# A change to a kernel

A Trainium2 kernel in raw Bass. Each change is traced through the code before it is run; then its result is given, and at the end why.

## The inputs

From the reference program:

~~~python
D_MODEL = 2048
BATCH = 1
SEQ = 256
DEPTH = 2
CHUNK = 64
NORM_EPS = 1e-6
MLSTM_HEADS = 4
MLSTM_DQK = 128
MLSTM_DV = 256
GATE_SOFTCAP = 15.0
RET_HEADS = 4
RET_DK = 256
RET_DV = 256
ROPE_BASE = 10000.0
GDN_QK_HEADS = 16
GDN_V_HEADS = 32
GDN_DK = 128
GDN_DV = 128
CONV_WIDTH = 4
D_FF = -(-8 * D_MODEL // (3 * 256)) * 256
MLSTM_QK_W = MLSTM_HEADS * MLSTM_DQK
MLSTM_V_W = MLSTM_HEADS * MLSTM_DV
RET_QK_W = RET_HEADS * RET_DK
RET_V_W = RET_HEADS * RET_DV
L0_SPLITS = [MLSTM_QK_W, MLSTM_QK_W, MLSTM_V_W, MLSTM_V_W, 2 * MLSTM_HEADS,
             RET_QK_W, RET_QK_W, RET_V_W, RET_V_W]
L0_IN_W = sum(L0_SPLITS)
L0_MIX_W = MLSTM_V_W + RET_V_W
GDN_QK_W = GDN_QK_HEADS * GDN_DK
GDN_V_W = GDN_V_HEADS * GDN_DV
GDN_CONV_C = 2 * GDN_QK_W + GDN_V_W
L1_SPLITS = [GDN_CONV_C, GDN_V_W, GDN_V_HEADS, GDN_V_HEADS]
L1_IN_W = sum(L1_SPLITS)
kernel_name = 'hybrid_mlstm_retention_gdn_trunk'
_drawn_inputs = setup_inputs
def setup_inputs(seed: int = 0) -> dict:
    key = jax.random.key(seed)
    ks = jax.random.split(key, 32)
    f32 = jnp.float32
    def dense(k, fan_in, fan_out):
        return jax.random.normal(k, (fan_in, fan_out), f32) * (fan_in ** -0.5)
    def gain(k, n):
        return 1.0 + 0.02 * jax.random.normal(k, (n,), f32)
    x = jax.random.normal(ks[0], (BATCH, SEQ, D_MODEL), f32)
    positions = jnp.broadcast_to(jnp.arange(SEQ, dtype=jnp.int32)[None, :], (BATCH, SEQ))
    i_bias = 0.1 * jax.random.normal(ks[1], (MLSTM_HEADS,), f32)
    f_bias = jnp.linspace(3.0, 6.0, MLSTM_HEADS, dtype=f32) + 0.1 * jax.random.normal(ks[2], (MLSTM_HEADS,), f32)
    dt = jnp.exp(jax.random.uniform(ks[3], (GDN_V_HEADS,), f32, minval=math.log(1e-3), maxval=math.log(1e-1)))
    return {
        'x': x,
        'positions': positions,
        'l0_norm_mix': gain(ks[4], D_MODEL),
        'l0_w_in': dense(ks[5], D_MODEL, L0_IN_W),
        'l0_gate_bias': jnp.concatenate([i_bias, f_bias]),
        'l0_mlstm_norm': gain(ks[6], MLSTM_V_W),
        'l0_w_out': dense(ks[7], L0_MIX_W, D_MODEL),
        'l0_norm_ffn': gain(ks[8], D_MODEL),
        'l0_w_gate': dense(ks[9], D_MODEL, D_FF),
        'l0_w_up': dense(ks[10], D_MODEL, D_FF),
        'l0_w_down': dense(ks[11], D_FF, D_MODEL),
        'l1_norm_mix': gain(ks[12], D_MODEL),
        'l1_w_in': dense(ks[13], D_MODEL, L1_IN_W),
        'l1_conv_w': jax.random.normal(ks[14], (CONV_WIDTH, GDN_CONV_C), f32) * (CONV_WIDTH ** -0.5),
        'l1_a_log': jnp.log(jax.random.uniform(ks[15], (GDN_V_HEADS,), f32, minval=1.0, maxval=16.0)),
        'l1_dt_bias': dt + jnp.log(-jnp.expm1(-dt)),
        'l1_gdn_norm': gain(ks[16], GDN_DV),
        'l1_w_out': dense(ks[17], GDN_V_W, D_MODEL),
        'l1_norm_ffn': gain(ks[18], D_MODEL),
        'l1_w_gate': dense(ks[19], D_MODEL, D_FF),
        'l1_w_up': dense(ks[20], D_MODEL, D_FF),
        'l1_w_down': dense(ks[21], D_FF, D_MODEL),
        'final_norm': gain(ks[22], D_MODEL),
    }
def setup_inputs(seed=0):
    import zlib
    import numpy as np
    out = dict(_drawn_inputs(seed))
    spreads = {}
    factors = {'l0_mlstm_norm': 6.029,
     'l0_norm_ffn': 3.506,
     'l1_norm_mix': 3.893,
     'l1_gdn_norm': 6.219,
     'l1_norm_ffn': 14.561,
     'final_norm': 8.017}
    for name, (base, spread) in spreads.items():
        noise = np.random.default_rng([zlib.crc32(name.encode()), seed]).standard_normal(out[name].shape)
        drawn = base * np.exp(spread * noise) if base else spread * noise
        out[name] = __import__('jax').numpy.asarray(drawn.astype(out[name].dtype))
    for name, factor in factors.items():
        out[name] = (out[name] * factor).astype(out[name].dtype)
    return out
~~~

## The kernel

This version passes the check below. Parts that the changes do not touch are left out, as marked.

~~~python
from contextlib import ExitStack
import numpy as np
import concourse.bass as bass
from concourse import mybir
F32 = mybir.dt.float32
F32R = mybir.dt.float32r
I32 = mybir.dt.int32
ALU = mybir.AluOpType
ACT = mybir.ActivationFunctionType
AX = mybir.AxisListType
P = 128
SEQ, D = 256, 2048
M = SEQ // P
KT = D // P
FF = -(-8 * D // (3 * 256)) * 256
FKT = FF // P
NB = 512
EPS = 1e-6
SLOTS = 4
MH, MDQK, MDV = 4, 128, 256
RH, RD = 4, 256
QKH, VH, GD = 16, 32, 128
CW = 4
ROUNDS = 4
LEAF = 32
HQ, HV = QKH // ROUNDS, VH // ROUNDS
# ... lines 27 to 36 left out
HALF = P // 2
# ... lines 38 to 40 left out
CONST_AT = {}
# ... lines 42 to 46 left out
def shape_constants():
    a, b = np.arange(P)[:, None], np.arange(P)[None, :]
    c = np.zeros((P, CONST_W), np.float32)
    def put(name, v):
        lo, hi = CONST_AT[name]
# ... lines 52 to 60 left out
    i, half = np.arange(LEAF)[None, :, None], np.arange(LEAF // 2)[None, None, :]
# ... lines 62 to 75 left out
UNIT0, BLOCK0, UPB = {}, {}, {}
# ... lines 77 to 81 left out
UNIT_END, BLOCK_END = _u, _b
# ... lines 83 to 125 left out
def build(nc, A, out):
    with ExitStack() as ctx:
        def sb(name, shape, dt=F32):
            return ctx.enter_context(nc.sbuf_tensor(name, shape, dt))
        def sem(name):
            return ctx.enter_context(nc.semaphore(name))
# ... lines 132 to 134 left out
        whi = sb("whi", [P, SLOTS, 2 * NB], F32R)
        wlo = sb("wlo", [P, SLOTS, 2 * NB], F32R)
        x = sb("x", [P, M, D])
        xs = sb("xs", [P, M, NB])
# ... lines 139 to 143 left out
        ssq = sb("ssq", [P, M, 4])
        mean = sb("mean", [P, M])
        rms = sb("rms", [P, M])
        rstd = sb("rstd", [P, M])
        epsc = sb("epsc", [P, 2])
# ... lines 149 to 195 left out
        A_ = at(64 * KB, [P, M, HV, P])
# ... lines 197 to 222 left out
        fgain = nc.alloc_sbuf_tensor_at("fgain", [P, D], F32, offset=hT_at)
        assert arena_end <= nc.sbuf_usable_end, (arena_end, nc.sbuf_usable_end)
        acc = [ctx.enter_context(nc.psum_tensor(f"acc{i}", [P, M, NB], F32)) for i in range(2)]
        aux = [ctx.enter_context(nc.psum_tensor(f"aux{i}", [P, 2 * NB], F32)) for i in range(2)]
# ... lines 227 to 229 left out
        raw_in = [sem(f"raw_in{i}") for i in range(SLOTS)]
        hi_done = sem("hi_done")
        lo_done = sem("lo_done")
        unit_used = sem("unit_used")
        acc_read = [sem(f"acc_read{i}") for i in range(2)]
# ... lines 235 to 238 left out
        xs_copied = sem("xs_copied")
        xt_ready = sem("xt_ready")
        xhi_done = sem("xhi_done")
        first_sq = sem("first_sq")
        first_hi = sem("first_hi")
        xlo_done = sem("xlo_done")
# ... lines 245 to 289 left out
        end_dve = sem("end_dve")
        o_sq = sem("o_sq")
        o_mean = sem("o_mean")
        o_root = sem("o_root")
        o_normed = sem("o_normed")
        o_stored = sem("o_stored")
        o_loaded = [sem(f"o_loaded{r}") for r in range(ROUNDS - 1)]
        gated = sem("gated")
# ... lines 298 to 304 stand in the diff
        def col_block(w, col):
            return w.rearrange("(k p) n -> p k n", p=P)[:, :, bass.ds(col, NB)]
        NORM_OF = {"out0": 1, "dn0": 2, "out1": 3, "dn1": 4}
        def l0_slots(mixer, w, slots=L0_SLOTS):
            if w in slots:
                next(mixer)
        def rounds(gdn, u):
            for r in range(ROUNDS):
                if FIRST_SLOT <= u - ROUND_AT[r] < ROUND_SLOTS:
                    gdn(r, u - ROUND_AT[r])
        tokens = lambda c: slice(c * P, (c + 1) * P)
        head = lambda h: slice(h * P, (h + 1) * P)
        flat = lambda t: t.rearrange("p a b -> p (a b)")
        quarter = lambda b: slice(b * LEAF, (b + 1) * LEAF)
        small = lambda slot, a, n: gate_t[:, slot, a:a + n]
        of_round = lambda slot, r, c: gate_t[:, slot, 32 * c + HV * r:32 * c + HV * r + HV]
# ... lines 321 to 324 left out
        def _(sp):
            def unit(w, u, j, col):
                sp.wait_ge(lo_done, u - (SLOTS - 1))
                sp.dma_start(wraw[:, j % SLOTS, :].rearrange("p (k n) -> p k n", k=2),
                             col_block(w, col)[:, 2 * j:2 * j + 2, :]).then_inc(raw_in[j % SLOTS], 16)
            def first_unit(w, col, j):
                sp.dma_start(wraw[:, j, :].rearrange("p (k n) -> p k n", k=2),
                             col_block(w, col)[:, 2 * j:2 * j + 2, :]).then_inc(raw_in[j], 16)
            def phase(name, n_body, lo, hi, cols, tiles=range(64)):
                upb = UPB[name]
                with sp.Fori(lo, hi) as i:
                    for b, (wt, col) in enumerate(cols(i)):
                        for j in range(upb):
                            u = UNIT0[name] + (i * n_body + b) * upb + j
                            sp.wait_ge(lo_done, u - (SLOTS - 1))
# ... lines 340 to 345 left out
            sp.dma_start(const[:, 0:P], A["shape_constants"][:, 0:P]).then_inc(first_in, 16)
            sp.dma_start(gains[:], A["gains"].rearrange("p (n k) -> p n k", n=4)).then_inc(first_in, 16)
# ... lines 348 to 361 left out
            sp.dma_start(const[:, P:], A["shape_constants"][:, P:]).then_inc(consts_in, 16)
# ... lines 363 to 366 left out
            sp.dma_start(mnorm[:], A["l0_mlstm_norm"].rearrange("(a n) -> a n", a=1).to_broadcast([P, MH * MDV])
                         ).then_inc(consts_in, 16)
            gate_columns(w0, L0_GATES, 0)
            for j in range(6, 2 * UPB["l0a"]):
                unit(w0, j, j % UPB["l0a"], L0_COLS[j // UPB["l0a"]])
            phase("l0a", 2, 1, 2, lambda i: [(w0, i * 2 * NB + L0_COLS[b]) for b in range(2)])
            phase("l0b", 2, 0, 1, lambda i: [(w0, i * 2 * NB + L0_COLS[4 + b]) for b in range(2)])
            for n in range(4):
                for b in range(2):
                    for j in range(UPB["l0c"]):
                        unit(w0, UNIT0["l0c"] + (2 * n + b) * UPB["l0c"] + j, j, L0_COLS[6 + 2 * n + b])
# ... lines 378 to 382 left out
            for b, col in enumerate(l1_cols):
                if b == 1:
                    sp.wait_ge(unit_used, UNIT0["l1"])
                    gate_columns(w1, L1_GATES, 1)
                    sp.dma_start(gnorm[:], A["l1_gdn_norm"].rearrange("(n a) -> n a", a=1)).then_inc(l1_const, 16)
                    sp.dma_start(conv_w[:], A["conv"].rearrange("p (c w) -> p c w", w=CW)).then_inc(l1_const, 16)
                    for n, g in enumerate(("l1_a_log", "l1_dt_bias")):
                        sp.dma_start(gate_t[:, 8, 32 * n:32 * n + 32], A[g].rearrange("(a n) -> a n", a=1).to_broadcast([P, 32])
                                     ).then_inc(l1_const, 16)
                for j in range(UPB["l1"]):
                    unit(w1, UNIT0["l1"] + b * UPB["l1"] + j, j, col)
            phase("out1", 2, 0, 2, lambda i: [(A["l1_w_out"], i * 2 * NB + b * NB) for b in range(2)], OUT1_W)
            phase("gu1", 2, 0, FF // NB, lambda i: [(A["l1_w_gate"], i * NB), (A["l1_w_up"], i * NB)])
            down1 = lambda i: [(A["l1_w_down"], i * 2 * NB + b * NB) for b in range(2)]
            phase("dn1", 2, 0, 1, down1)
            sp.wait_ge(unit_used, UNIT0["dn1"])
# ... lines 399 to 410 stand in the diff
                with pool.Fori(0, 2) as i:
                    for b in range(2):
                        pool.wait_ge(acc_read[b], i + (BLOCK0[name] // 2 + 1))
                        nc.gpsimd.tensor_copy(x[:, :, bass.ds(i * 2 * NB + b * NB, NB)], xs[:]).then_inc(xs_copied, 1)
            def sums_of(r, c):
                at = VH * c + HV * r
                return sums_dram[at:at + HV, :].rearrange("(a h) n -> a (h n)", a=1).to_broadcast([P, HV * P])
            def decay_rows(r):
                for c in range(M):
                    pool.dma_start(EA[:, c].rearrange("p h n -> p (h n)"), sums_of(r, c)).then_inc(ea_loaded, 16)
                for c in range(M):
                    pool.wait_ge(ea_loaded, 16 * D_AT(r, M - 1))
                    nc.gpsimd.tensor_tensor(EA[:, c], C["neg"][:, 0:P].unsqueeze(1).to_broadcast([P, HV, P]), EA[:, c], ALU.subtract
                                            ).then_inc(ea_masked, 1)
            def decay_columns(r):
# ... lines 426 to 429 left out
                for c in range(M):
                    pool.wait_ge(et_loaded, 16 * D_AT(r, M - 1))
                    nc.gpsimd.tensor_tensor(ET[:, c], C["neg_t"].unsqueeze(1).to_broadcast([P, HV, P]), ET[:, c], ALU.add
# ... lines 433 to 465 left out
            for n in range(3):
                pool.wait_ge(acc_read[n % 2], BLOCK0["dn1"] // 2 + n // 2 + 1)
                nc.gpsimd.tensor_copy(x[:, :, n * NB:(n + 1) * NB], xs[:]).then_inc(xs_copied, 1)
        @block.tensor
        def _(pe):
            def hi_products(pair, k, hi, lo, slot, kk, first):
                wh = whi[:, slot, kk * NB:(kk + 1) * NB]
                for m in range(M):
                    tok = slice(m * P, (m + 1) * P)
                    nc.tensor.matmul(pair[m], hi[:, k, tok], wh, start=first, stop=False)
                    nc.tensor.matmul(pair[m], lo[:, k, tok], wh, start=False, stop=False)
            def lo_products(pair, k, k_last, hi, slot, kk):
                wl = wlo[:, slot, kk * NB:(kk + 1) * NB]
                for m in range(M):
                    mm = nc.tensor.matmul(pair[m], hi[:, k, m * P:(m + 1) * P], wl, start=False, stop=k_last)
                return mm
            def gemm_block(name, base_u, base_b, hi, lo, slot0, parity, midway=None, fresh=False, between=None, tiles=range(64)):
                upb = UPB[name]
                if not fresh:
                    pe.wait_ge(acc_read[parity], base_b)
                for j in range(upb):
                    pair = [acc[parity][:, m, :] for m in range(M)]
                    slot = (slot0 + j) % SLOTS
                    pe.wait_ge(hi_done, base_u + (j + 1))
                    for kk in range(2):
                        hi_products(pair, tiles[2 * j] + kk, hi, lo, slot, kk, j == 0 and kk == 0)
                    pe.wait_ge(lo_done, base_u + (j + 1))
                    for kk in range(2):
                        mm = lo_products(pair, tiles[2 * j] + kk, 2 * j + kk == 2 * upb - 1, hi, slot, kk)
                    mm.then_inc(unit_used, 1)
                    if j == 3 and midway is not None:
# ... lines 497 to 502 stand in the diff
                o = aux4[2][0:w, 0:SEQ]
                for k in range(KT):
                    w_hi, w_lo = (g[layer][:, k * w:(k + 1) * w] for g in (gw_hi, gw_lo))
                    nc.tensor.matmul(o, w_hi, hT_hi[:, k, :], start=k == 0, stop=False)
                    nc.tensor.matmul(o, w_lo, hT_hi[:, k, :], start=False, stop=False)
                    mm = nc.tensor.matmul(o, w_hi, hT_lo[:, k, :], start=False, stop=k == KT - 1)
                mm.then_inc(gw_used, 1)
            def gate_transposes(layer):
                pe.wait_ge(gates_out, layer + 1)
                w = GW[layer]
                for m in range(M):
                    mm = nc.tensor.transpose(aux4[2 + m][:, 0:w], gates_T[layer][0:w, m * P:(m + 1) * P], ident[0:w, 0:w])
                mm.then_inc(gates_tr, 1)
            def transposes(src, dst, n):
                for t in range(n):
                    for m in range(M):
                        mm = nc.tensor.transpose(dst[:, t * SEQ + m * P:t * SEQ + (m + 1) * P],
                                                 src(m, t), ident)
                return mm
            def body(name, i, n_body, hi, lo, midways, fresh=(), between=None, tiles=range(64)):
                for b in range(n_body):
                    upb = UPB[name]
                    gemm_block(name, i * (n_body * upb) + (UNIT0[name] + b * upb),
                               i * (n_body // 2) + (BLOCK0[name] + b) // 2, hi, lo, b * upb, b % 2,
                               midways[b], b in fresh, between, tiles)
            xs_tile = lambda m, t: xs[:, m, t * P:(t + 1) * P]
            prod_tile = lambda m, t: prod[:, m, t * P:(t + 1) * P]
            def residual_phase(name, hi, lo, transposed, tiles=range(64), last_f=None, between=None):
                done = 4 * (NORM_OF[name] - 1)
                def xt(i, b):
                    def f():
                        pe.wait_ge(acc_read[1 - b], i + (BLOCK0[name] // 2 + b))
                        pe.wait_ge(xlo_done, i * 2 + (done + b + 3))
# ... lines 536 to 545 stand in the diff
                        pe.wait_ge(acc_read[1], BLOCK0[name] // 2 + 2)
                        transposes(xs_tile, aux[0], 4).then_inc(xt_ready, 1)
                    if w == 5:
                        pe.wait_ge(xlo_done, 4 * (NORM_OF[name] + 1))
                return between
            def ffn(name, after, n0):
                def tr(i):
                    def f():
                        pe.wait_ge(acc_read[1], i + BLOCK0[name] // 2)
# ... lines 555 to 558 left out
                body(name, 0, 2, hT_hi, hT_lo, [None, None], between=last_x_block(after))
                body(name, 1, 2, hT_hi, hT_lo, [tr(1), None])
                with pe.Fori(2, FF // NB) as i:
                    body(name, i, 2, hT_hi, hT_lo, [tr(i), None])
# ... lines 563 to 565 left out
            def projected(blocks):
                for b in range(2):
                    pe.wait_ge(acc_read[b], blocks // 2)
            def l0_mixer():
                pe.wait_ge(consts_in, 16 * 4)
                for i in range(2 * M):
                    yield
                    l0(f"rot{i}_mul")
                    for t in range(2 * RH):
                        mm = nc.tensor.transpose(aux[i % 2][:, t * P:(t + 1) * P], rot[:, t // 2, t % 2, :], ident)
                    mm.then_inc(l0_step, 1)
# ... lines 577 to 580 left out
                for dst, col in ((aux[0], QM), (aux[1], KM)):
                    mm = transposes(lambda m, t: pr[:, m, col + t * P:col + (t + 1) * P], dst, MH)
                mm.then_inc(l0_step, 1)
                for h in range(RH):
# ... lines 585 to 589 left out
                    for d in range(2):
                        mm = nc.tensor.matmul(aux4[0][:, SEQ:3 * P], krT[:, 2 * h + d, P:], qrT[:, 2 * h + d, P:],
                                              start=d == 0, stop=d == 1)
                    mm.then_inc(l0_step, 1)
# ... lines 594 to 608 left out
                for h in range(MH):
# ... lines 610 to 616 left out
                    for i in range(3):
                        mm = nc.tensor.transpose(aux4[0][:, i * P:(i + 1) * P], d_sb[:, i * P:(i + 1) * P], ident)
                    mm.then_inc(l0_step, 1)
# ... lines 620 to 645 left out
                nc.tensor.matmul(aux4[3][:, 0:64], C["after"], la, start=True, stop=True).then_inc(gate_step, 1)
            def gdn(r, s):
                def conv_transposes(b, to):
                    pe.wait_ge(acc_read[b % 2], (BLOCK0["l1"] + 4 * r + b) // 2 + 1)
                    transposes(lambda m, t: qkv[:, m, b * NB + t * P:b * NB + (t + 1) * P], to, 4).then_inc(conv_tr, 1)
                def token_major(b, to):
                    pe.wait_ge(conv_silu, TOK_AT(r, b))
                    for m in range(M):
                        for t in range(4):
                            mm = nc.tensor.transpose(to[:, m * NB + t * P:m * NB + (t + 1) * P],
                                                     conv_out[b][:, t, tokens(m)], ident)
                    mm.then_inc(tok_tr, 1)
                def products(first, to):
                    for c in range(M):
                        for h in range(HQ):
                            mm = nc.tensor.matmul(to[:, head(HQ * c + h)], qkT[:, 4 + h, tokens(c)], qkT[:, first + h, tokens(c)],
                                                  start=True, stop=True)
                    mm.then_inc(gram, 1)
                def per_head(to, left, right):
                    for h in range(HV):
                        mm = nc.tensor.matmul(to[:, head(h)], left(h), right(h), start=True, stop=True)
                    return mm
                def quarters(to, left, right):
                    for h in range(HV):
                        mm = nc.tensor.matmul(to[0:HALF, h * HALF:(h + 1) * HALF], left(h), right(h), start=True, stop=True)
                    mm.then_inc(lev_psum, 1)
                def level_q(c, to):
                    for h in range(HV):
                        for b in (0, 2):
                            mm = nc.tensor.matmul(to[quarter(b), h * LEAF:(h + 1) * LEAF], A_[quarter(b + 1), c, h, quarter(b)],
                                                  TT[quarter(b + 1), c, h, quarter(b + 1)], start=True, stop=True)
                    mm.then_inc(lev_psum, 1)
                def level_t(c, to):
                    for h in range(HV):
# ... lines 680 to 682 left out
                        mm = nc.tensor.matmul(to[quarter(1), h * LEAF:(h + 1) * LEAF], Q32[quarter(0), c, h, :],
                                              T[quarter(0), c, h, quarter(0)], start=True, stop=True)
                    mm.then_inc(lev_psum, 1)
# ... lines 686 to 713 left out
                if s == 24:
                    pe.wait_ge(gram_mask, GRAM_AT(r, "kk"))
# ... lines 716 to 766 left out
            def first_transposes(n):
                pe.wait_ge(x_in[n], 16)
                if n >= 2:
                    pe.wait_ge(xlo_done, n - 1)
                transposes(lambda m, t: x[:, m, n * NB + t * P:n * NB + (t + 1) * P], first_xt[n], 4).then_inc(xt_ready, 1)
            def first_blocks(w):
                if w in (0, 2):
                    first_transposes(2 + w // 2)
                if w in (1, 3, 5):
                    pe.wait_ge(xlo_done, (w + 3) // 2)
            first_transposes(0)
            first_transposes(1)
            pe.wait_ge(xlo_done, 1)
# ... lines 780 to 787 left out
            body("l0c", 0, 8, hT_hi, hT_lo, [None] * 8, between=lambda w: l0_slots(mixer, w + 16))
# ... lines 789 to 793 left out
            residual_phase("out0", mixT_hi, mixT_lo, True, between=last_heads)
            last_f = ffn("gu0", "out0", 0)
            residual_phase("dn0", fT_hi, fT_lo, True, last_f=last_f[0], between=last_f[1])
            last_x = last_x_block("dn0")
# ... lines 798 to 804 left out
            def between_l1(w):
# ... lines 806 to 808 left out
                if w == GATES_AT + 4:
                    gate_transposes(1)
                if w == GATES_AT + 10:
                    gdn_gates()
                rounds(gdn, w)
                if w in O_SLOTS:
                    if w == O_SLOTS[0]:
                        pe.wait_ge(o_normed, ROUNDS)
# ... lines 817 to 823 stand in the diff
            residual_phase("out1", oT_hi, oT_lo, True, OUT1_O, between=last_round)
            last_f = ffn("gu1", "out1", FF // NB)
            residual_phase("dn1", fT_hi, fT_lo, False, last_f=last_f[0], between=last_f[1])
        @block.scalar
        def _(act):
            def body(name, i, n_body, hook):
                upb = UPB[name]
                for b in range(n_body):
                    for j in range(upb):
                        w = b * upb + j
                        s = w % SLOTS
                        act.wait_ge(raw_in[s], i * (n_body * upb // SLOTS * 16) + 16 * ((UNIT0[name] + w) // SLOTS + 1))
                        if not (isinstance(i, int) and i * n_body * upb + UNIT0[name] + w < SLOTS):
                            act.wait_ge(unit_used, i * (n_body * upb) + (UNIT0[name] + w - SLOTS + 1))
                        nc.scalar.activation(whi[:, s, :], wraw[:, s, :], ACT.Copy).then_inc(hi_done, 1)
                        hook(i, b, j)
            def gate_hi(layer):
                act.wait_ge(gw_in, 16 * (layer + 1))
                nc.scalar.activation(gw_hi[layer][:], gw_raw[layer][:], ACT.Copy).then_inc(gw_hi_done, 1)
            def gates_copy(layer):
                act.wait_ge(gw_used, layer + 1)
                w = GW[layer]
                nc.scalar.activation(gates_T[layer][0:w, :], aux4[2][0:w, 0:SEQ], ACT.Copy).then_inc(gates_out, 1)
            def copy_out(name, n, parity, dst, func=ACT.Copy):
                act.wait_ge(unit_used, n * UPB[name] + (UNIT0[name] + UPB[name]))
                for m in range(M):
                    a = nc.scalar.activation(dst(m), acc[parity][:, m, :], func, scale=rstd[:, m:m + 1])
                return a.then_inc(acc_read[parity], 1)
            def root(norm):
                act.wait_ge(mean_done, norm + 1)
                nc.scalar.activation(rms[:], mean[:], ACT.Sqrt, bias=epsc[:, 0:1], scale=1.0 / D).then_inc(rms_done, 1)
                act.wait_ge(rstd_done, norm + 1)
            def squares_of(n, src):
                for m in range(M):
                    a = nc.scalar.activation(aux[1][:, m * NB:(m + 1) * NB], src(m), ACT.Square,
                                             accum_out=ssq[:, m, bass.ds(n, 1)])
                return a
            def x_hi(norm, n, xt):
                act.wait_ge(xt_ready, n + (4 * norm + 1))
                for t in range(4):
                    a = nc.scalar.activation(hT_hi[:, bass.ds(n * 4 + t, 1), :].rearrange("p a b -> p (a b)"),
                                             xt[:, t * SEQ:(t + 1) * SEQ], ACT.Copy,
                                             scale=gains[:, norm, bass.ds(n * 4 + t, 1)])
                return a
            def x_block(norm, n, src):
# ... lines 869 to 871 left out
                a.then_inc(xhi_done, 1)
            def residual_phase(name, first_block=lambda j: None):
                norm = NORM_OF[name]
                def hook(i, b, j):
                    if isinstance(i, int) and i == 0 and b == 0:
                        first_block(j)
                    if j == 7 and not (b == 0 and isinstance(i, int) and i == 0):
                        n = i * 2 + (b - 1)
                        act.drain()
                        act.wait_ge(acc_read[1 - b], i + (BLOCK0[name] // 2 + b))
                        x_block(norm, n, lambda m: xs[:, m, :])
                body(name, 0, 2, hook)
                with act.Fori(1, 2) as i:
                    body(name, i, 2, hook)
            def last_x_block(name):
                act.drain()
                act.wait_ge(acc_read[1], BLOCK0[name] // 2 + 2)
                x_block(NORM_OF[name], 3, lambda m: xs[:, m, :])
            def ffn(name, after, n0):
# ... lines 891 to 894 left out
                def hook(i, b, j):
# ... lines 896 to 900 left out
                    if b == 1 and j == 3:
                        if not (first and n0 == 0):
                            act.wait_ge(acc_read[1], i + BLOCK0[name] // 2)
# ... lines 904 to 920 left out
            def done(a):
# ... lines 922 to 1029 left out
            last_f = ffn("gu0", "out0", 0)
# ... lines 1031 to 1044 left out
            def gdn(r, s):
                def tap(b):
                    act.wait_ge(conv_tr, TOK_AT(r, b))
                    for t in range(4):
                        w = conv_tile(r, b) + t
                        a = nc.scalar.activation(conv_out[b][:, t, :], conv_psum[b][:, t * SEQ:(t + 1) * SEQ], ACT.Copy,
                                                 scale=conv_w[:, w, CW - 1:CW])
# ... lines 1052 to 1060 left out
                def output_squares(c):
                    for h in range(HV):
                        a = nc.scalar.activation(flat(k_tok[:])[:, head(h)], o_r[:, c, head(h)], ACT.Square,
                                                 accum_out=small(6, HV * c + h, 1))
# ... lines 1065 to 1075 left out
                def value_rows(b):
                    act.wait_ge(tok_tr, TOK_AT(r, b))
                    for c in range(M):
                        for h in range(4):
                            n = HV * c + 4 * (b == V1) + h
                            a = nc.scalar.activation(v_tok[int(b == V1)][:, c, h, :], aux[0][:, c * NB + h * P:c * NB + (h + 1) * P], ACT.Copy,
                                                     scale=small(3, n, 1))
                    a.then_inc(tok_copy, 1)
                def level_copy(step, dst, rows, cols):
                    for c in range(M):
                        act.wait_ge(lev_psum, LEVEL_PSUM(r, f"{step}_{c}"))
# ... lines 1087 to 1103 left out
                if s == 6:
                    nc.scalar.activation(small(2, 8, 8), small(2, 0, 8), ACT.Sqrt, bias=epsc[:, 0:1], scale=1.0).then_inc(root_set, 1)
# ... lines 1106 to 1135 left out
                if s == 27:
                    nc.scalar.activation(small(2, 32, 8), small(2, 24, 8), ACT.Sqrt, bias=epsc[:, 1:2], scale=float(GD)).then_inc(root_set, 1)
# ... lines 1138 to 1150 left out
                if s == 33:
                    act.wait_ge(end_psum, END_PSUM(r, "vn0"))
                    nc.scalar.activation(o_r[:, 0, :], aux[0][:, :], ACT.Copy).then_inc(end_act, 1)
                if s == 34:
                    if not r:
                        act.wait_ge(xs_copied, 8)
                    act.wait_ge(end_psum, END_PSUM(r, "s"))
                    nc.scalar.activation(flat(St), aux[0][:, :], ACT.Copy).then_inc(end_act, 1)
                if s == 36:
# ... lines 1160 to 1164 left out
                    nc.scalar.activation(o_r[:, 1, :], aux[0][:, :], ACT.Copy).then_inc(end_act, 1)
# ... lines 1166 to 1172 left out
                if s == 41:
                    act.wait_ge(o_mean, r + 1)
                    nc.scalar.activation(small(6, 16, 16), small(6, 16, 16), ACT.Sqrt, bias=epsc[:, 0:1], scale=1.0 / GD).then_inc(o_root, 1)
# ... lines 1176 to 1188 left out
            def o_split(n):
                act.wait_ge(o_tr, 2 * n + 2)
                for g in range(2):
                    t = O_AT[O_ORDER[n]] * HV + 4 * g
                    nc.scalar.activation(oT_hi[:, t:t + 4, :].rearrange("p a b -> p (a b)"), aux[g][:, :], ACT.Copy, scale=gnorm[:, 0:1]
                                         ).then_inc(o_hi, 1)
            def hook_l1(i, b, j):
                w = b * UPB["l1"] + j
                if w == 3:
                    last_x_block("dn0")
                if w == 4:
                    root(2)
# ... lines 1201 to 1212 left out
                    o_split(O_SLOTS.index(w - AHEAD))
            body("l1", 0, 24, hook_l1)
            def last_round(j):
                if j == 3:
                    z_out(7)
                if j == 7:
                    o_split(3)
            residual_phase("out1", last_round)
# ... lines 1221 to 1232 stand in the diff
            def body(name, i, n_body, hook):
                upb = UPB[name]
                for b in range(n_body):
                    for j in range(upb):
                        w = b * upb + j
                        s = w % SLOTS
                        dve.wait_ge(hi_done, i * (n_body * upb) + (UNIT0[name] + w + 1))
                        if not (isinstance(i, int) and i * n_body * upb + UNIT0[name] + w < SLOTS):
                            dve.wait_ge(unit_used, i * (n_body * upb) + (UNIT0[name] + w - SLOTS + 1))
                        V.tensor_tensor(wlo[:, s, :], wraw[:, s, :], whi[:, s, :].bitcast(F32), ALU.subtract).then_inc(lo_done, 1)
                        hook(i, b, j)
# ... lines 1244 to 1247 left out
            def recip(norm):
                dve.wait_ge(rms_done, norm + 1)
                V.reciprocal(rstd[:], rms[:]).then_inc(rstd_done, 1)
                dve.drain()
            def x_lo(norm, n):
                dve.wait_ge(xhi_done, n + (4 * norm + 1))
                xt = aux[0] if norm else first_xt[n]
                if norm < 4:
# ... lines 1256 to 1261 left out
                    a.then_inc(xlo_done, 1)
            def mean_square():
                V.tensor_reduce(mean[:], ssq[:], AX.X, ALU.add).then_inc(mean_done, 1)
            def residual_phase(name, first_block=lambda j: None):
                norm = NORM_OF[name]
                def add(n, parity):
                    dve.wait_ge(unit_used, n * UPB[name] + (UNIT0[name] + UPB[name]))
                    if not (norm == 1 and isinstance(n, int) and n == 0):
                        dve.wait_ge(xs_copied, n + 4 * (norm - 1))
                    dve.wait_ge(xhi_done, n + 4 * norm)
                    V.tensor_tensor(xs[:], acc[parity][:, :, :], x[:, :, bass.ds(n * NB, NB)], ALU.add
                                    ).then_inc(acc_read[parity], 1)
                def x_gain(n):
                    dve.wait_ge(consts_in, 16 * 5)
                    dve.wait_ge(xs_copied, n + 13)
                    part = x[:, :, bass.ds(n * NB, NB)]
                    V.tensor_tensor(part, part, fgain[:, bass.ds(n * NB, NB)].unsqueeze(1).to_broadcast([P, M, NB]), ALU.mult
                                    ).then_inc(x_gained, 1)
                def hook(i, b, j):
                    if b == 0 and isinstance(i, int) and i == 0:
                        first_block(j)
                        return
                    if j == 3:
                        add(i * 2 + (b - 1), (b + 1) % 2)
                    if j == 7:
                        x_lo(norm, i * 2 + (b - 1))
                    if norm == 4 and not (isinstance(i, int) and i == 0):
                        if j == 9:
                            x_gain(i * 2 + (b - 2))
                        if b == 1 and j == 12:
                            x_gain(i * 2)
                body(name, 0, 2, hook)
                with dve.Fori(1, 2) as i:
                    body(name, i, 2, hook)
                def last_x_block(j):
                    if j == 1:
                        add(3, 1)
                    if j == 3:
                        x_lo(norm, 3)
                        mean_square()
                    if j == 4:
                        recip(norm)
                return last_x_block
            def ffn(name, after, last_x_block, n0):
                norm = NORM_OF[after]
                def up(i):
                    dve.wait_ge(acc_read[0], i + BLOCK0[name] // 2)
                    dve.wait_ge(unit_used, i * (2 * UPB[name]) + UNIT0[name])
                    if isinstance(i, int) and i == 1:
                        dve.wait_ge(xs_copied, 4 * norm)
# ... lines 1312 to 1316 left out
                    a.then_inc(acc_read[1], 1)
# ... lines 1318 to 1335 left out
                def last_f(j):
# ... lines 1337 to 1361 left out
            V.memset(epsc[:, 1:2], GD * EPS).then_inc(eps_set, 1)
# ... lines 1363 to 1367 left out
            a.then_inc(xlo_done, 1)
# ... lines 1369 to 1373 left out
            def done(a):
# ... lines 1375 to 1397 left out
                V.tensor_scalar(d_rows[:, 0, :], C["after"], lf[0], None, ALU.mult)
                V.tensor_scalar(d_rows[:, 1, :], C["ones"], lf[1], None, ALU.mult)
                V.tensor_scalar(d_rows[:, 2, :], C["after"], lf[1], None, ALU.mult)
# ... lines 1401 to 1550 left out
            last_x_block = residual_phase("out0", last_heads)
            last_f = ffn("gu0", "out0", last_x_block, 0)
            last_x_block = residual_phase("dn0", last_f)
            def gdn_gates():
                dve.wait_ge(l1_const, 16 * 4)
                dve.wait_ge(gates_tr, 2)
                for m in range(M):
                    mm = slice(32 * m, 32 * m + 32)
# ... lines 1559 to 1569 left out
                for m in range(M):
                    mm = slice(32 * m, 32 * m + 32)
# ... lines 1572 to 1578 left out
            def gdn(r, s):
# ... lines 1580 to 1689 left out
                if s == 36:
                    dve.wait_ge(end_psum, END_PSUM(r, "o1"))
                    V.tensor_tensor(o_r[:, 1, :], aux[1][:, :], flat(qs[:]), ALU.add).then_inc(end_dve, 1)
# ... lines 1693 to 1701 left out
                if s == 42:
# ... lines 1703 to 1708 left out
                    V.tensor_tensor(o, o, small(6, 48, 16).unsqueeze(2).to_broadcast([P, M * HV, GD]), ALU.mult).then_inc(o_normed, 1)
            def gate(n):
# ... lines 1711 to 1714 left out
                dve.wait_ge(acc_read[n % 2], (BLOCK0["l1"] + Z_BLOCK) // 2 + n // 2 + 1)
# ... lines 1716 to 1724 left out
            def hook_l1(i, b, j):
                w = b * UPB["l1"] + j
                if b == 0:
                    last_x_block(j)
                if w == GATES_AT:
                    gate_lo(1)
                if w in (GATES_AT + 6, GATES_AT + 8, GATES_AT + 13):
                    next(gates, None)
                if w in Z_GATED:
                    gate(Z_GATED.index(w))
                rounds(gdn, w - AHEAD)
                if w - AHEAD in O_SLOTS:
                    o_split(O_SLOTS.index(w - AHEAD))
            body("l1", 0, 24, hook_l1)
# ... lines 1739 to 1757 stand in the diff
def layout(inputs):
    arrays = {f"in_{name}": np.ascontiguousarray(inputs[name]) for name in WEIGHTS}
    gains = [np.asarray(inputs[n]).reshape(KT, P).T for n in ("l0_norm_mix", "l0_norm_ffn", "l1_norm_mix", "l1_norm_ffn")]
    arrays["in_gains"] = np.ascontiguousarray(np.concatenate(gains, 1))
    conv = np.asarray(inputs["l1_conv_w"]).reshape(CW, -1, P)
    arrays["in_conv"] = np.ascontiguousarray(conv.transpose(2, 1, 0).reshape(P, -1))
    arrays["in_positions"] = np.ascontiguousarray(np.asarray(inputs["positions"]).reshape(M, P).T)
    arrays["in_shape_constants"] = shape_constants()
    return arrays
def kernel(**inputs):
# ... lines 1768 to 1773 left out
    out = nc.dram_tensor("out_y", (SEQ, D), F32, kind="ExternalOutput").ap()
    build(nc, aps, out)
    r = run_bass_kernel_spmd(nc, [arrays], core_ids=[0])
    return r.results[0]["out_y"].reshape(1, SEQ, D)
~~~

## The check

Each version is built for the chip and then run in the instruction-level simulator with its race detector on. The run must end, and the outputs must be finite and agree with the reference within bounds. A version can fail by a data race, a semaphore race, a deadlock, NaN or inf, wrong values, a read of memory that it has not written, or a refusal by the build. The simulator fills memory that was never written with NaN and refuses most reads of bytes that still belong to an earlier tile.

## Change 1, to the kernel above

~~~diff
--- before.py
+++ after.py
@@ -298,7 +298,13 @@
         o_tr = sem("o_tr")
         o_hi = sem("o_hi")
         o_lo = sem("o_lo")
-        epi_step = [sem(f"epi_step{m}") for m in range(M)]
+        half_done = sem("half_done")
+        last_added = sem("last_added")
+        last_squares = sem("last_squares")
+        last_mean = sem("last_mean")
+        last_rms = sem("last_rms")
+        last_rstd = sem("last_rstd")
+        epi_step = [[sem(f"epi_step{m}_{n}") for n in range(4)] for m in range(M)]
         l1_const = sem("l1_const")
         x_gained = sem("x_gained")
         out_done = sem("out_done")
@@ -399,12 +405,11 @@
             sp.dma_start(fgain[:], A["final_norm"].rearrange("(a n) -> a n", a=1).to_broadcast([P, D])
                          ).then_inc(consts_in, 16)
             phase("dn1", 2, 1, 2, down1)
-            half = lambda n: slice(n * D // 2, (n + 1) * D // 2)
-            for n in range(2):
-                for m in range(M):
-                    sp.wait_ge(epi_step[m], n + 1)
-                    sp.dma_start(out[m * P:(m + 1) * P, half(n)], x[:, m, half(n)]).then_inc(out_done, 16)
-            sp.wait_ge(out_done, 16 * 2 * M)
+            for m in range(M):
+                for n in (1, 0, 2, 3):
+                    sp.wait_ge(epi_step[m][n], 1)
+                    sp.dma_start(out[m * P:(m + 1) * P, n * NB:(n + 1) * NB], x[:, m, n * NB:(n + 1) * NB]).then_inc(out_done, 16)
+            sp.wait_ge(out_done, 16 * 4 * M)
         @block.gpsimd
         def _(pool):
             def keep_x(name):
@@ -497,6 +502,34 @@
                         midway()
                     if between is not None:
                         between(slot0 + j)
+            def last_gemm_block(name, hi, lo):
+                upb = UPB[name]
+                base_u, base_b = UNIT_END - upb, BLOCK_END // 2 - 1
+                units_done = lambda j: (base_u + j + 1, (base_u + j) % SLOTS)
+                pe.wait_ge(acc_read[1], base_b)
+                for j in range(upb - SLOTS):
+                    n, slot = units_done(j)
+                    pe.wait_ge(hi_done, n)
+                    for kk in range(2):
+                        hi_products([acc[1][:, m, :] for m in range(M)], 2 * j + kk, hi, lo, slot, kk, j == 0 and kk == 0)
+                    pe.wait_ge(lo_done, n)
+                    for kk in range(2):
+                        mm = lo_products([acc[1][:, m, :] for m in range(M)], 2 * j + kk, False, hi, slot, kk)
+                    mm.then_inc(unit_used, 1)
+                for m in range(M):
+                    tok = slice(m * P, (m + 1) * P)
+                    for j in range(upb - SLOTS, upb):
+                        n, slot = units_done(j)
+                        pe.wait_ge(hi_done, n)
+                        for kk in range(2):
+                            wh = whi[:, slot, kk * NB:(kk + 1) * NB]
+                            nc.tensor.matmul(acc[1][:, m, :], hi[:, 2 * j + kk, tok], wh, start=False, stop=False)
+                            nc.tensor.matmul(acc[1][:, m, :], lo[:, 2 * j + kk, tok], wh, start=False, stop=False)
+                        pe.wait_ge(lo_done, n)
+                        for kk in range(2):
+                            mm = nc.tensor.matmul(acc[1][:, m, :], hi[:, 2 * j + kk, tok], wlo[:, slot, kk * NB:(kk + 1) * NB],
+                                                  start=False, stop=j == upb - 1 and kk == 1)
+                    mm.then_inc(half_done, 1)
             def gate_products(layer):
                 pe.wait_ge(gw_lo_done, layer + 1)
                 w = GW[layer]
@@ -536,10 +569,13 @@
                         transposes(xs_tile, aux[0], 4).then_inc(xt_ready, 1)
                     return f if transposed else None
                 body(name, 0, 2, hi, lo, [last_f, xt(0, 1)], between=between, tiles=tiles)
+                if not transposed:
+                    gemm_block(name, UNIT_END - 2 * UPB[name], BLOCK_END // 2 - 1, hi, lo, 0, 0)
+                    last_gemm_block(name, hi, lo)
+                    return
                 with pe.Fori(1, 2) as i:
                     body(name, i, 2, hi, lo, [xt(i, 0), xt(i, 1)], tiles=tiles)
-                if transposed:
-                    pe.wait_ge(xlo_done, done + 4 + 3)
+                pe.wait_ge(xlo_done, done + 4 + 3)
             def last_x_block(name):
                 def between(w):
                     if w == 1:
@@ -817,7 +853,7 @@
                     o_transposes(O_SLOTS.index(w))
             body("l1", 0, 24, hT_hi, hT_lo, [None] * 24, between=between_l1)
             def last_round(w):
-                if w == 7:
+                if w == 4:
                     o_transposes(3)
                 if w == 11:
                     pe.wait_ge(o_lo, 8)
@@ -1221,12 +1257,16 @@
             last_f = ffn("gu1", "out1", FF // NB)
             residual_phase("dn1", last_f)
             nc.scalar.activation(gate_t[:, 9, 0:1], epsc[:, 0:1], ACT.Sqrt)
-            last_x_block("dn1")
-            root(4)
-            act.wait_ge(x_gained, 4)
-            for n in range(2):
-                nc.scalar.activation(x[:, 1, n * D // 2:(n + 1) * D // 2], x[:, 1, n * D // 2:(n + 1) * D // 2], ACT.Copy, scale=rstd[:, 1:2]
-                                     ).then_inc(epi_step[1], 1)
+            act.drain()
+            act.wait_ge(x_gained, 1)
+            for m in range(M):
+                act.wait_ge(last_added, m + 1)
+                nc.scalar.activation(aux[1][:, m * NB:(m + 1) * NB], xs[:, m, :], ACT.Square, accum_out=ssq[:, m, 3:4]
+                                     ).then_inc(last_squares, 1)
+                act.wait_ge(last_mean, m + 1)
+                nc.scalar.activation(rms[:, m:m + 1], mean[:, m:m + 1], ACT.Sqrt, bias=epsc[:, 0:1], scale=1.0 / D).then_inc(last_rms, 1)
+                act.wait_ge(last_rstd, m + 1)
+                nc.scalar.activation(x[:, m, 0:NB], x[:, m, 0:NB], ACT.Copy, scale=rstd[:, m:m + 1]).then_inc(epi_step[m][0], 1)
         @block.vector
         def _(dve):
             V = nc.vector
@@ -1739,19 +1779,26 @@
             def last_round(j):
                 if j == 5:
                     gate(7)
-                if j == 9:
+                if j == 8:
                     o_split(3)
             last_x_block = residual_phase("out1", last_round)
             last_f = ffn("gu1", "out1", last_x_block, FF // NB)
-            last_x_block = residual_phase("dn1", last_f)
-            last_x_block(1)
-            dve.drain()
-            V.tensor_tensor(x[:, :, 3 * NB:], xs[:], fgain[:, 3 * NB:].unsqueeze(1).to_broadcast([P, M, NB]), ALU.mult).then_inc(x_gained, 1)
-            last_x_block(3)
-            last_x_block(4)
-            for n in range(2):
-                V.tensor_scalar(x[:, 0, n * D // 2:(n + 1) * D // 2], x[:, 0, n * D // 2:(n + 1) * D // 2], rstd[:, 0:1], None, ALU.mult
-                                ).then_inc(epi_step[0], 1)
+            residual_phase("dn1", last_f)
+            dve.wait_ge(xs_copied, 3 + 4 * 3)
+            dve.wait_ge(xhi_done, 3 + 4 * 4)
+            for m in range(M):
+                dve.wait_ge(half_done, m + 1)
+                V.tensor_tensor(xs[:, m, :], acc[1][:, m, :], x[:, m, 3 * NB:], ALU.add).then_inc(last_added, 1)
+                dve.drain()
+                V.tensor_tensor(x[:, m, 3 * NB:], xs[:, m, :], fgain[:, 3 * NB:], ALU.mult)
+                dve.wait_ge(last_squares, m + 1)
+                V.tensor_reduce(mean[:, m:m + 1], ssq[:, m, :], AX.X, ALU.add).then_inc(last_mean, 1)
+                dve.wait_ge(last_rms, m + 1)
+                V.reciprocal(rstd[:, m:m + 1], rms[:, m:m + 1]).then_inc(last_rstd, 1)
+                dve.drain()
+                for n in range(1, 4):
+                    V.tensor_scalar(x[:, m, n * NB:(n + 1) * NB], x[:, m, n * NB:(n + 1) * NB], rstd[:, m:m + 1], None, ALU.mult
+                                    ).then_inc(epi_step[m][n], 1)
 WEIGHTS = ["x", "l0_w_in", "l0_gate_bias", "l0_mlstm_norm", "l0_w_out", "l0_w_gate", "l0_w_up", "l0_w_down",
            "l1_w_in", "l1_a_log", "l1_dt_bias", "l1_gdn_norm", "l1_w_out", "l1_w_gate", "l1_w_up", "l1_w_down",
            "final_norm"]
~~~

### Trace

1. The diff, in order.
   - Semaphores: `epi_step` becomes 2 x 4; `half_done`, `last_added`, `last_squares`, `last_mean`, `last_rms` and `last_rstd` are new.
   - SP: eight output DMAs of [128, 512] replace four of [128, 1024].
   - PE: `last_gemm_block` is new; it touches `acc[1]`, `whi`, `wlo`, `unit_used` and `half_done`.
   - PE: the second `dn1` body is unrolled, and the final `xlo_done` wait loses its `if`.
   - PE: `o_transposes(3)` moves from unit 7 to unit 4 of `out1`.
   - ACT: the tail goes per token half m, over `aux[1]`, `ssq`, `rms` and `x`.
   - DVE: `o_split(3)` moves from 9 to 8; the tail goes per half, over `xs`, `x`, `mean` and `rstd`.

2. Sizes. FF = 22 * 256 = 5632, so FKT = 44. A unit holds two k tiles, so UPB["dn1"] = 22, and four blocks make 88 units. With U = UNIT0["dn1"], UNIT_END = U + 88. With B = BLOCK0["dn1"], BLOCK_END = B + 4.

3. The semaphore count grows by 6 + 8 - 2 = 12. The skill's limit is 256 per core. The printed declarations run over some 75 lines, mostly one each, with a few short lists, so nothing shown approaches the limit.

4. Do the unrolled indices match the old loop? At i = 1, b = 0 the old call gave base_u = 44 + U, base_b = 1 + B//2, slot0 = 0, parity 0. The new call gives UNIT_END - 44 = U + 44 and BLOCK_END//2 - 1 = B//2 + 1. For the last block base_u = U + 66 and slot (U + 66 + j) % 4. ACT fills slot (22 + j) % 4, which is 2, 3, 0, 1. These agree when U is a multiple of 4. ACT's own wait, `(UNIT0[name] + w) // SLOTS + 1` on `raw_in[w % SLOTS]`, needs the same property in the passing code. The `midways` of this second trip were None for `dn1`, so nothing is dropped there.

5. The last four units no longer raise `unit_used`. Does anyone need them? PE raises it for j = 0..17, so it ends at U + 66 + 18 = U + 84 = UNIT_END - 4. The last ACT and DVE unit has index UNIT_END - 1 and waits for UNIT_END - 1 - 4 + 1 = UNIT_END - 4. It is met exactly. The DVE `add(3, 1)`, which wanted U + 88, is gone because `last_x_block` is no longer called. The SP wait on `unit_used` in `dn1` is for U only.

6. Units 18..21 are resident together: four slots, four units, each slot freed by units 14..17. For m = 0 PE waits `hi_done` and `lo_done` up to UNIT_END, and for m = 1 these are already met. No slot is overwritten afterwards, since no unit follows.

7. Accumulation flags. `start` is set at j = 0, kk = 0 for each m, and `acc[1][:, m, :]` is 512 fp32 = 2 KiB, one bank. Every later product has start=False. For each m all 44 tiles get three products: j 0..17 in the pair loop, 18..21 in the m loop. `half_done` sits on the last matmul of each m. The skill on TensorE says matmuls complete in program order, so it covers that bank's whole sum. DVE then reads bank m = 0 while PE writes bank m = 1: different banks, so no collision.

8. PE's entry wait is `acc_read[1]` >= B//2 + 1. `add(1, 1)` runs at i = 1, b = 0, j = 3 and supplies it. The removed last increment of `acc_read[1]` (B//2 + 2) was awaited by ACT's `last_x_block("dn1")`, also removed. Pool's closing loop asks for B//2 + 1 on both parities and B//2 + 2 on parity 0 only. Nobody is left waiting.

9. DVE's first write of `xs[:, 0, :]`. Pool's copy of block 2 must be done: `wait_ge(xs_copied, 15)`; three residual phases give 12 and the closing three copies give 15. ACT's squares of block 2 must be done: `xhi_done` >= 19; sixteen come from norms 0..3 and three from norm 4's n = 0, 1, 2. Both thresholds are reached by the last increment available, so they cannot pass early.

10. The ping-pong at m = 0: DVE adds (`last_added` 1), drains, multiplies, waits `last_squares` 1. ACT waits `last_added` 1, squares, waits `last_mean` 1. DVE reduces (1), waits `last_rms` 1. ACT roots (1), waits `last_rstd` 1. DVE takes the reciprocal (1), drains and scales. At m = 1 every value is 2. No cycle appears, and each semaphore has one producing engine.

11. Same-engine reads on DVE. The skill warns that back-to-back Vector instructions can read stale data. `xs` is followed by `dve.drain()` before the multiply. `rstd[:, m]` is followed by a drain before the scaling, which also covers the gained block 3. Blocks 1 and 2 of `x` were gained at j = 9 and j = 12 of the last body, ahead of both drains. The gain of block 2 waits for `xs_copied` 15.

12. ACT's scaling of `x[:, m, 0:NB]` waits only `x_gained` >= 1 instead of 4. Which gain is first? At i = 1, b = 0, j = 9, `x_gain(i * 2 - 2)` is n = 0, exactly block 0. Blocks 1 to 3 are scaled on DVE, so ACT never touches them. `rstd[:, m]` is ordered by `last_rstd`.

13. `ssq[:, m, 0:3]` comes from norm 4 blocks 0..2, and DVE has passed `xhi_done` 19; column 3 comes with `last_squares`. `aux[1]` is rewritten by ACT after its own `act.drain()`; PE in `dn1` makes no transposes. `mean`, `rms` and `rstd` columns differ between m = 0 and m = 1. Operands are legal: one PSUM input in the add, fp32 written to PSUM.

14. SP waits each `epi_step[m][n]` for 1. ACT raises n = 0, DVE n = 1..3. The total is 16 * 8 = 128 = 16 * 4 * M, and the slices cover 2048 columns.

15. `o_transposes(3)` at unit 4: can PE stall on `gate(7)`, which DVE does at j = 5? DVE's unit 5 needs `unit_used` at UNIT0 + 2; PE has already raised UNIT0 + 5. ACT's `z_out(7)` is at j = 3, before its unit 5. So the gate comes without PE advancing. ACT's `o_split(3)` at j = 7 needs unit 7, free once `unit_used` is UNIT0 + 4.

16. DVE's `o_split(3)` at j = 8 needs unit 8's high part, made by ACT straight after its j = 7 hook, and `unit_used` UNIT0 + 5, which PE's unit 4 raised. PE waits `o_lo` 8 at w = 11, later than all these. The body of `o_transposes`, with its waits on `gated` and on `aux` being free, is left out. An implicit order through `lo_done` of unit 7 would be lost if it had none, but the `gated` semaphore exists, and earlier calls inside `l1` run at scattered slots under the same function.

17. Weighing: no printed line shows a cycle, a lost increment or an unordered access. The riskiest new access is DVE's read of `acc[1][:, 0, :]` beside PE's writes to the other half; bank separation and `half_done` close it. The remaining doubt is the unseen guard of `o_transposes(3)`. The forecast is that the version should pass.

Verdict before the run: it passes the check (chance of passing: 85 in 100).

### Result

The version passed the check. It also gave the right result on a Trainium2 chip.

## Why change 1 passed

A near version failed with a data race:

~~~text
RaceCondition: Single-core race (core 0)
READ(whi) without proper synchronization with prior op WRITE(whi) which is Activation instruction #1713, but this READ is only synchronized with Activation instructions through #1712.
Prior Instruction I-16575 : ACT Activation wait:S[unit_used]>=881 out=[dt.float32r@whi_set:[[4096, 128], [1, 1024]]] in=[dt.float32@wraw_set:[[4096, 128], [1, 1024]], 0, 1, 0] func=ActivationFunctionType.Copy  update:S[hi_done]++1
[cut]
~~~

From that version to this one:

~~~diff
--- before.py
+++ after.py
@@ -571,5 +571,5 @@
                 body(name, 0, 2, hi, lo, [last_f, xt(0, 1)], between=between, tiles=tiles)
                 if not transposed:
-                    body(name, 1, 1, hi, lo, [None])
+                    gemm_block(name, UNIT_END - 2 * UPB[name], BLOCK_END // 2 - 1, hi, lo, 0, 0)
                     last_gemm_block(name, hi, lo)
                     return
~~~

The easiest place to break was the call that replaces the first block of the second trip of `dn1`: `gemm_block(name, UNIT_END - 2 * UPB[name], BLOCK_END // 2 - 1, hi, lo, 0, 0)`. With 22 units a block and U the first unit of `dn1`, its base is U + 88 - 44 = U + 44. PE therefore waits for `hi_done` U + 45 before it reads the third block's first unit.

The near version called `body(name, 1, 1, hi, lo, [None])`. `body` computes `i * (n_body * upb) + (UNIT0[name] + b * upb)`, so n_body = 1 gives U + 22, and the first wait is `hi_done` U + 23. That wait was met a block earlier. The `acc_read[0]` threshold also falls by one, since `1 // 2` is 0.

The message agrees. The ACT copy waits `unit_used` >= 881 and, by `w - SLOTS + 1`, makes unit 884. From the printed widths U comes to 840, so 884 = U + 44. PE's read is ordered only through the preceding Activation, #1712, not #1713.

The rule comes from the code: where PE's wait on `hi_done` is what orders its read, that wait must reach the count that its own unit's copy raises. The last block stays right because `last_gemm_block` takes U + 66, and `half_done` follows each half's final product.

The trace in hindsight. The forecast was right. Step 4 decided it: it recomputed U + 44 and B//2 + 1 for the replaced call, which is exactly where the near version differs. Steps 5 to 10 recount correctly.

Step 13's "PE in `dn1` makes no transposes" was not established: `[last_f, xt(0, 1)]` still passes `last_f` into the first block, and that body is left out. The tail's writes to `aux[1]` come much later, and the run reports no fault there.

Step 16 rested on the left-out body of `o_transposes`. The pass settles that doubt for the moves to units 4 and 8. Step 3's semaphore total could not be formed, and the build settles it. The chip's right result was also reported.

To carry over. When a loop trip is unrolled into a call with another body count, recompute the base unit and block that its waits use. A base one block too low turns every producer wait into one already met.
